# A change to a kernel

A Trainium2 kernel in Tile for eight cores. Each change is traced through the code before it is run; then its result is given, and at the end why.

## The inputs

From the reference program:

~~~python
D_MODEL = 2048
BATCH = 1
SEQ = 256
DEPTH = 2
MIX_WIDTH = D_MODEL
RWKV_WIDTH = MIX_WIDTH // 2
RWKV_HEAD = 64
RWKV_HEADS = RWKV_WIDTH // RWKV_HEAD
DECAY_LORA = 64
ICLR_LORA = 64
VRES_LORA = 32
GATE_LORA = 128
ATTN_WIDTH = MIX_WIDTH - RWKV_WIDTH
ATTN_HEAD = 128
ATTN_HEADS = ATTN_WIDTH // ATTN_HEAD
MOBA_BLOCK = 256
MOBA_TOPK = 3
QUERY_CHUNK = 16
ROPE_THETA = 10000.0
D_FF = 4 * D_MODEL
NORM_EPS = 1e-6
LNX_EPS = 64e-5
N_SHIFT = 3 * RWKV_WIDTH + DECAY_LORA + ICLR_LORA + GATE_LORA
N_IN = N_SHIFT + 3 * ATTN_WIDTH
kernel_name = 'hybrid_rwkv7_moba_sandwich'
_drawn_inputs = setup_float32
def setup_float32(seed: int = 0) -> dict:
    key = jax.random.key(0)
    ks = iter(jax.random.split(key, 32))
    nrm = lambda shape, scale: jax.random.normal(next(ks), shape, jnp.float32) * scale
    gain = lambda shape: 1.0 + nrm(shape, 0.05)
    unif = lambda shape: jax.random.uniform(next(ks), shape, jnp.float32)
    L, Lv, C = DEPTH, DEPTH - 1, RWKV_WIDTH
    return {
        'x': nrm((BATCH, SEQ, D_MODEL), 1.0),
        'norm_mix_pre': gain((L, D_MODEL)),
        'norm_mix_post': gain((L, D_MODEL)),
        'norm_mlp_pre': gain((L, D_MODEL)),
        'norm_mlp_post': gain((L, D_MODEL)),
        'w_in': nrm((L, D_MODEL, N_IN), D_MODEL ** -0.5),
        'w_in_vres': nrm((Lv, D_MODEL, VRES_LORA), D_MODEL ** -0.5),
        'shift_mu': unif((L, N_SHIFT)),
        'shift_mu_vres': unif((Lv, VRES_LORA)),
        'decay_w0': nrm((L, C), 0.5),
        'decay_w2': nrm((L, DECAY_LORA, C), 0.5 * DECAY_LORA ** -0.5),
        'iclr_a0': nrm((L, C), 0.5),
        'iclr_a2': nrm((L, ICLR_LORA, C), 0.5 * ICLR_LORA ** -0.5),
        'vres_v0': nrm((Lv, C), 0.5),
        'vres_v2': nrm((Lv, VRES_LORA, C), 0.5 * VRES_LORA ** -0.5),
        'gate_g2': nrm((L, GATE_LORA, C), GATE_LORA ** -0.5),
        'k_k': 0.85 + nrm((L, C), 0.05),
        'k_a': gain((L, C)),
        'r_k': nrm((L, RWKV_HEADS, RWKV_HEAD), 0.1),
        'lnx_gain': gain((L, C)),
        'lnx_bias': nrm((L, C), 0.01),
        'w_out': nrm((L, MIX_WIDTH, D_MODEL), MIX_WIDTH ** -0.5),
        'w_up': nrm((L, D_MODEL, D_FF), D_MODEL ** -0.5),
        'w_down': nrm((L, D_FF, D_MODEL), D_FF ** -0.5),
    }
def setup_float32(seed=0):
    import zlib
    import numpy as np
    out = dict(_drawn_inputs(seed))
    spreads = {}
    factors = {'k_k': 4.206, 'lnx_bias': 5.364}
    for name, (base, spread) in spreads.items():
        noise = np.random.default_rng([zlib.crc32(name.encode()), seed]).standard_normal(out[name].shape)
        drawn = base * np.exp(spread * noise) if base else spread * noise
        out[name] = __import__('jax').numpy.asarray(drawn.astype(out[name].dtype))
    for name, factor in factors.items():
        out[name] = (out[name] * factor).astype(out[name].dtype)
    return out
def setup_inputs():
    return {k: jnp.asarray(v).astype(jnp.bfloat16) for k, v in setup_float32(0).items()}
~~~

## The kernel

This version passes the check below. Parts that the changes do not touch are left out, as marked.

~~~python
import math
import numpy as np
import ml_dtypes
import concourse.bass as bass
import concourse.tile as tile
from concourse import mybir
BF = mybir.dt.bfloat16
F32 = mybir.dt.float32
I32 = mybir.dt.int32
AF = mybir.ActivationFunctionType
ALU = mybir.AluOpType
PSUM = bass.MemoryType.PSUM
PE_NS = 66
GROUPS = [list(range(8))]
DEPTH = 2
LOGW = math.exp(-0.5)
MESH = ("core_a", "core_b", "hbm")
RING = 30
PLANS = []
BONUS = (0, 2000, 4000, 6000, 8000, 10000, 12000, 15000, 18000)
PHASE = 1873
TRIES = 100
INFLIGHT = 2500
SHARE = {
    "xg_0": "c1024_0_0",
    "qk0_0": "c1024_0_0",
    "sc0_0": "c1024_0_0",
    "og_0": "c1024_0_0",
    "u00_0": "c1024_0_0",
    "xg_1": "c1024_0_1",
    "qk1_1": "c1024_0_1",
    "sc1_1": "c1024_0_1",
    "og_1": "c1024_0_1",
    "u10_1": "c1024_0_1",
    "sm00_0": "c1024_1_0",
    "xgp_0": "c1024_1_0",
    "u01_0": "c1024_1_0",
    "sm01_1": "c1024_1_1",
    "xgp_1": "c1024_1_1",
    "u11_1": "c1024_1_1",
    "sm10_0": "c1024_2_0",
    "ogg_0": "c1024_2_0",
    "sm11_1": "c1024_2_1",
    "ogg_1": "c1024_2_1",
    "sg_0": "c2048_0_0",
    "ob00_0": "c2048_0_0",
    "relu_0": "c2048_0_0",
    "sg_1": "c2048_0_1",
    "ob10_1": "c2048_0_1",
    "relu_1": "c2048_0_1",
    "h0_0": "c256_0_0",
    "lo10_0": "c256_0_0",
    "sqk_0": "c256_0_0",
    "va0_0": "c256_0_0",
    "gsg0_0": "c256_0_0",
    "ya0_0": "c256_0_0",
    "h0_1": "c256_0_1",
    "lo11_1": "c256_0_1",
    "sqk_1": "c256_0_1",
    "va1_1": "c256_0_1",
    "gsg1_1": "c256_0_1",
    "ya1_1": "c256_0_1",
    "h1_0": "c256_1_0",
    "lt00_0": "c256_1_0",
    "sa0_0": "c256_1_0",
    "yr0_0": "c256_1_0",
    "vd0_0": "c256_1_0",
    "h1_1": "c256_1_1",
    "lt01_1": "c256_1_1",
    "sa1_1": "c256_1_1",
    "y51_1": "c256_1_1",
    "yr1_1": "c256_1_1",
    "vd1_1": "c256_1_1",
    "hs00_0": "c256_2_0",
    "lt10_0": "c256_2_0",
    "y50_0": "c256_2_0",
    "hs01_1": "c256_2_1",
    "lt11_1": "c256_2_1",
    "hs10_0": "c256_3_0",
    "vb0_0": "c256_3_0",
    "qr0_0": "c256_3_0",
    "rk20_0": "c256_3_0",
    "gs0_0": "c256_3_0",
    "hs11_1": "c256_3_1",
    "vb1_1": "c256_3_1",
    "qr1_1": "c256_3_1",
    "rk21_1": "c256_3_1",
    "sb_1": "c256_3_1",
    "junk_0": "c512_0_0",
    "lo_0": "c512_0_0",
    "gd0_0": "c512_0_0",
    "pe0_0": "c512_0_0",
    "pT0_0": "c512_0_0",
    "b10_0": "c512_0_0",
    "ee_0": "c512_0_0",
    "xo_0": "c512_0_0",
    "vf0_0": "c512_13_0",
    "vd2_0": "c512_13_0",
    "vdd_0": "c512_19_0",
    "vn_0": "c512_19_0",
    "lo_1": "c512_1_1",
    "gd1_1": "c512_1_1",
    "pe1_1": "c512_1_1",
    "pT1_1": "c512_1_1",
    "b11_1": "c512_1_1",
    "qa_1": "c512_5_1",
    "k21_1": "c512_5_1",
    "bb1_1": "c512_5_1",
    "kn_1": "c512_6_1",
    "r1_1": "c512_6_1",
    "qa_0": "c512_8_0",
    "k20_0": "c512_8_0",
    "vf1_1": "c512_8_1",
    "vd2_1": "c512_8_1",
    "kn_0": "c512_9_0",
    "kr1_0": "c512_9_0",
    "junk_1": "c516_0_1",
    "zm1w_1": "c516_0_1",
    "te_1": "c516_0_1",
    "zm1g_1": "c516_0_1",
    "zm1k_1": "c516_0_1",
    "cs1_1": "c516_0_1",
    "rn_1": "c516_0_1",
    "ar1_1": "c516_0_1",
    "ee_1": "c516_0_1",
    "zm1x_1": "c516_0_1",
    "xo_1": "c516_0_1",
    "Pm1_1": "c516_3_1",
    "pn1_1": "c516_3_1",
    "lgg1_1": "c516_3_1",
    "v1_1": "c516_3_1",
    "cs0_0": "c516_5_0",
    "rn_0": "c516_5_0",
    "ar0_0": "c516_5_0",
    "ge_0": "c516_5_0",
    "pn0_0": "c516_5_0",
    "lgg0_0": "c516_5_0",
    "Qm0_0": "c516_7_0",
    "bb0_0": "c516_7_0",
    "v0_0": "c516_7_0",
    "te_0": "c520_2_0",
    "k0_0": "c520_2_0",
    "r0_0": "c520_2_0",
    "gb0_0": "c520_2_0",
    "st1_0": "c520_2_0",
    "k1_1": "c520_2_1",
    "zm1r_1": "c520_2_1",
    "zm1v_1": "c520_2_1",
    "ge_1": "c520_2_1",
    "gb1_1": "c520_2_1",
    "vdd_1": "c520_2_1",
    "vn_1": "c520_2_1",
}
class Op:
    __slots__ = ("eng", "fn", "dur", "lat", "acc", "deps", "succ", "prio", "start", "end", "idx", "nd", "ready", "a", "coll", "seg", "q", "after", "name", "st", "order")
    def __init__(self, eng, fn, dur, lat, acc):
        self.eng, self.fn, self.dur, self.lat, self.acc = eng, fn, dur, lat, acc
        self.deps, self.succ = {}, []
        self.seg, self.q, self.after = 0, None, []
        self.st = -1
        self.coll = None
def _box(ap):
    size = mybir.dt.size(ap.dtype)
    pat = list(ap.ap)
    row = pat[0][0]
    off = ap.offset
    p0, f0 = (off // row, off % row) if row else (0, off)
    ext = sum((n - 1) * st for st, n in pat[1:]) + 1
    if ap.space == PSUM:
        return ap.tensor.name, 0, 128, 0, 2048
    return ap.tensor.name, p0, p0 + pat[0][1], f0 * size, (f0 + ext) * size
class Planner:
    LAT = {"PE": 195, "DVE": 150, "ACT": 165, "POOL": 100, "DMA": 930, "X": 450, "SP": 650}
    def __init__(self):
        self.ops = []
        self.prev = {}
        self.slots = {}
        self.cur = -1
        self.seg = 0
        self.born = {}
    def track(self, key, bufs, t):
        self.born[t.name] = len(self.ops)
        lst = self.slots.setdefault(key, [])
        if len(lst) >= bufs:
            self.prev[t.name] = lst[-bufs]
        lst.append(t.name)
    def add(self, eng, fn, dur, reads, writes):
        op = Op(eng, fn, dur, self.LAT[eng], [(_box(a), False) for a in reads] + [(_box(a), True) for a in writes])
        op.st = self.cur
        op.seg = self.seg
        self.ops.append(op)
        return op
    def dep(self, op, on, lat):
        if on is not op:
            op.deps[on] = max(op.deps.get(on, 0), lat)
    def lat(self, a, b):
        if a.eng == b.eng == "PE":
            return 0
        if a.eng == b.eng:
            return {"DVE": 127, "ACT": 127}.get(a.eng, a.lat)
        return a.lat
    def link(self):
        hist = {}
        first = {}
        bank = {}
        for op in self.ops:
            for (nm, p0, p1, f0, f1), wr in op.acc:
                h = hist.setdefault(nm, [])
                if nm in self.prev:
                    first.setdefault(nm, []).append(op)
                for (q0, q1, g0, g1, o, w) in h:
                    if op.eng == o.eng == "PE" and f1 == g1 == 2048:
                        continue
                    if (wr or w) and q0 < p1 and p0 < q1 and g0 < f1 and f0 < g1:
                        raw = w and not (wr and o.eng == op.eng == "PE")
                        self.dep(op, o, self.lat(o, op) if raw or o.eng != op.eng else 0)
            for (nm, p0, p1, f0, f1), wr in op.acc:
                h = hist[nm]
                if wr:
                    h[:] = [e for e in h if not (p0 <= e[0] and e[1] <= p1 and f0 <= e[2] and e[3] <= f1)]
                h.append((p0, p1, f0, f1, op, wr))
            if op.eng == "PE":
                nm = next(x[0] for x, wr in op.acc if wr)
                if nm in bank:
                    self.dep(op, bank[nm], op.deps.get(bank[nm], 0))
                bank[nm] = op
        users = {}
        for op in self.ops:
            for (nm, *_), wr in op.acc:
                users.setdefault(nm, set()).add(op)
        for nm, ops in first.items():
            for o in users.get(self.prev[nm], ()):
                for op in ops:
                    self.dep(op, o, self.lat(o, op) if o.eng != op.eng else 0)
    def plan(self):
        self.link()
        for i, op in enumerate(self.ops):
            op.idx = i
            op.nd = len(op.deps)
            op.ready = 0.0
        for op in self.ops:
            for d in op.deps:
                d.succ.append(op)
        order, stack = [], [o for o in self.ops if o.nd == 0]
        while stack:
            o = stack.pop()
            order.append(o)
            for c in o.succ:
                c.nd -= 1
                if c.nd == 0:
                    stack.append(c)
        assert len(order) == len(self.ops), "cycle"
        for o in reversed(order):
            o.prio = o.dur + max([c.deps[o] + c.prio for c in o.succ], default=0)
        def cost(v):
            self.simulate(v)
            return max(o.end for o in self.ops)
        rng = np.random.default_rng(1)
        best = min((cost(v), v) for v in [(b,) * 4 for b in BONUS])
        def search(best, tries):
            for _ in range(tries):
                v = list(best[1])
                lo = int(rng.integers(4))
                hi = int(rng.integers(lo, 4)) + 1
                d = float(rng.choice([-1, 1])) * float(rng.choice([300, 1000, 3000, 8000]))
                v[lo:hi] = [x + d for x in v[lo:hi]]
                c = cost(tuple(v))
                if c < best[0]:
                    best = (c, tuple(v))
            return best
        def holds(best):
            self.simulate(best[1])
            trigs = sorted((o for o in self.ops if o.coll is not None and o.coll[1]), key=lambda o: o.start)
            for t in trigs:
                self.simulate(best[1])
                late = [o for o in self.ops if o.q is not None and o.q.eng == "SP" and t.end + 400 < o.end and o.q.start < t.end]
                if not late:
                    continue
                q = min(late, key=lambda o: o.q.start).q
                if t in q.deps:
                    continue
                q.deps[t] = 60
                t.succ.append(q)
                try:
                    c = cost(best[1])
                except AssertionError:
                    c = float("inf")
                if c <= best[0]:
                    best = (c, best[1])
                    q.after.append(t)
                else:
                    del q.deps[t]
                    t.succ.remove(q)
            return best
        best = search(best, TRIES)
# ... lines 296 to 300 left out
    def simulate(self, bonus):
        for o in self.ops:
            o.nd = len(o.deps)
            o.ready = 0.0
            o.order = o.prio + (bonus[o.seg] if o.st == 0 else 0)
        ticks = []
        cand = {}
        free = {}
        held, opened, closed = None, [], set()
        def push(o):
            e = "DMA" if o.eng == "X" else o.eng
            cand.setdefault(e, []).append(o)
            free.setdefault(e, 0.0)
        for o in self.ops:
            if o.nd == 0:
                push(o)
        done, seq = [], 0
        while True:
            best = None
            for e, lst in cand.items():
                if not lst:
                    continue
                pool = lst
                if e == "POOL" and (held is not None or len(opened) >= 2 and opened[-2] not in closed):
                    pool = [o for o in lst if o.coll is None or o.coll[1]]
                if not pool:
                    continue
                t = max(free[e], min(o.ready for o in pool))
                if best is None or t < best[0]:
                    best = (t, e, pool)
            if best is None:
                break
            t, e, pool = best
            if e == "DMA":
                o = min(pool, key=lambda o: (o.ready, o.idx))
            else:
                o = max((o for o in pool if o.ready <= t), key=lambda o: (o.order, -o.idx))
            cand[e].remove(o)
            dur = o.dur
            if e == "PE":
                k = int((t + PHASE) / 3413.33)
                while len(ticks) <= k:
                    ticks.append(0.0)
                hot = k > 0 and ticks[k - 1] >= 3060
                full = hot and not (k > 1 and ticks[k - 2] >= 3060)
                dur *= 0.81 if full else 1.0 if hot else 1.62
                ticks[k] += o.dur / 66 * 128
            o.start, o.end = t, t + dur
            free[e] = o.end
            if o.coll is not None:
                ex, kind = o.coll
                if kind == 0:
                    held = ex
                    opened.append(ex)
                if kind & 2 and held is ex:
                    held = None
                if kind & 4:
                    closed.add(ex)
            done.append((o.start, seq, o))
            seq += 1
            for c in o.succ:
                c.nd -= 1
                c.ready = max(c.ready, o.end + c.deps[o])
                if c.nd == 0:
                    push(c)
        assert len(done) == len(self.ops), (len(done), len(self.ops))
        done.sort(key=lambda d: d[:2])
        return [o for _, _, o in done]
class Rec:
    def __init__(self, pl, eng, real):
        self._pl, self._eng, self._real = pl, eng, real
    def __getattr__(self, m):
        fn = getattr(self._real, m)
        def rec(*a, **k):
            aps = [x for x in list(a) + list(k.values()) if isinstance(x, bass.AP)]
            out = k["out"] if "out" in k else a[0]
            writes = [out] + ([k["accum_out"]] if "accum_out" in k else [])
            reads = [x for x in aps if not any(x is w for w in writes)]
            n = out.free_size()
            f4 = out.dtype == F32 or any(x.dtype == F32 for x in reads)
            if self._eng == "PE":
                dur = 66 * n / 128
                if any(x.dtype == F32 for x in reads):
                    dur = max(2 * dur, 213)
                if m == "matmul" and not k.get("start"):
                    reads = reads + [out]
            elif self._eng == "DVE":
                dur = 66 + 1.04 * n * (1 if f4 else 0.5)
                if m == "scalar_tensor_tensor":
                    dur = 130 + 1.04 * n
                if m == "tensor_tensor_scan":
                    dur = 130 + 2.08 * n
                if m == "reduce_max":
                    dur = 66 + 1.04 * reads[0].free_size()
                if m == "bn_stats":
                    dur = 131
            elif self._eng == "POOL":
                dur = {"memset": 30, "tensor_copy": 95 + 1.05 * n}.get(m, 95 + 2.5 * n)
            else:
                dur = (52 if m == "copy" else 94) + 0.83 * n
                if "accum_out" in k:
                    dur += 93
                if isinstance(k.get("scale"), bass.AP) or isinstance(k.get("bias"), bass.AP):
                    dur += 93
            self._pl.add(self._eng, lambda: fn(*a, **k).ins.name, dur, reads, writes)
        return rec
def input_shard_spec():
    return {
        "w_up": (None, None, MESH),
        "w_down": (None, MESH, None),
        "decay_w0": (None, MESH),
        "decay_w2": (None, None, MESH),
        "iclr_a0": (None, MESH),
        "iclr_a2": (None, None, MESH),
        "vres_v0": (None, MESH),
        "vres_v2": (None, None, MESH),
        "gate_g2": (None, None, MESH),
        "k_k": (None, MESH),
        "k_a": (None, MESH),
        "r_k": (None, MESH, None),
        "lnx_gain": (None, MESH),
        "lnx_bias": (None, MESH),
    }
def _const_arrays():
    bf = ml_dtypes.bfloat16
    s = np.arange(128)[:, None]
# ... lines 427 to 429 left out
    c = {}
    c["ident"] = np.eye(128, dtype=np.float32).astype(bf)
    c["identf"] = np.eye(128, dtype=np.float32)
    c["msc"] = np.concatenate([strict, incl, strict, incl], axis=1).astype(bf)
    lv = []
    for b in (1, 2, 4, 8, 16, 32, 64):
        m = (s // (2 * b) == t // (2 * b)) & (t % (2 * b) < b) & (s % (2 * b) >= b)
        lv.append(m.astype(np.float32) + np.eye(128, dtype=np.float32))
    c["mlv"] = np.concatenate(lv, axis=1).astype(bf)
    c["mca"] = np.where(s >= t, 0.0, -1e30).astype(np.float32)
# ... lines 440 to 451 left out
    groups = {
        "pf": (np.float32, [("b8", b8)]),
        "pb": (bf, [("ident", c["ident"])]),
        "qm": (bf, [("mlv", c["mlv"])]),
        "qb": (bf, [("hd", hd), ("msc", c["msc"]), ("m0", np.concatenate([ml0, ml0.T], axis=1)), ("bh", bh), ("ii", ii)]),
        "qf": (np.float32, [("identf", c["identf"]), ("cos", c["cos"]), ("sin", c["sin"]), ("mca", c["mca"])]),
    }
    c = {}
    for g, (dt, items) in groups.items():
        c[g] = (np.concatenate([v.astype(dt) for _, v in items], axis=1), [(k, v.shape[1]) for k, v in items])
    return c
def kernel(tc, ins, outs):
    nc = tc.nc
    pl = Planner()
    V, S, T = Rec(pl, "DVE", nc.vector), Rec(pl, "ACT", nc.scalar), Rec(pl, "PE", nc.tensor)
    G = Rec(pl, "POOL", nc.gpsimd)
    Sync = mybir.DependencyInfo(mybir.DependencyClass.Sync, mybir.DependencyReason.DATA)
    out = outs[0]
    x_in = ins["x"][:, :, :].rearrange("b s d -> (b s) d")
    out2 = out[:, :, :].rearrange("b s d -> (b s) d")
    pid = nc.sync.partition_id()
    from contextlib import ExitStack
    with ExitStack() as es:
        cp = es.enter_context(tc.tile_pool(name="const", bufs=1))
        wp = es.enter_context(tc.tile_pool(name="ring", bufs=RING))
        gp = es.enter_context(tc.tile_pool(name="gath", bufs=1))
        sp = es.enter_context(tc.tile_pool(name="work", bufs=1))
        pp = es.enter_context(tc.tile_pool(name="psum", bufs=1, space=PSUM))
        cur = [0]
        def alloc(pool, shape, dt, tag, bufs, name):
            t = pool.tile(shape, dt, tag=tag, bufs=bufs, name=name)
            pl.track((id(pool), tag), bufs, t[:].tensor)
            return t
        def bank(hf, tag, dt=F32):
            return alloc(pp, [128, 512 if dt == F32 else 1024], dt, f"{tag}_{hf}", 1, f"{tag}_{hf}")
        def wk(shape, dt, tag, bufs=None):
            if bufs is None:
                bufs = 2 if shape[-1] <= 8 else 1
            t = f"{tag}_{cur[0]}"
            return alloc(sp, shape, dt, SHARE.get(t, t), 1 if t in SHARE else bufs, tag)
        def ring(shape, name):
            return alloc(wp, shape, BF, "w", RING, name)
        def dma(eng, out, in_, after=None):
            box = {}
            def issue():
                d = eng.dma_start(out=out, in_=in_)
                box["ins"] = d.ins
                if after is not None:
                    tc.add_manual_dep(d.ins, after[1]["ins"].name, Sync, reason="bounded prefetch")
                for t in op.q.after:
                    tc.add_manual_dep(d.ins, t.name, Sync, reason="exchange first")
            n = out.nbytes() / 330 * (2 if in_.ap[-1][1] * 2 < 512 else 1)
            if eng is nc.sync:
                q = pl.add("SP", lambda: None, 390, [], [])
                op = pl.add("DMA", issue, max(n, 4), [], [out])
                if len(spq) > 0:
                    pl.dep(q, spq[-1], 0)
                spq.append(q)
            else:
                q = pl.add("ACT", issue, 392, [], [out])
                op = pl.add("DMA", lambda: None, max(n, 4), [], [out])
                pl.dep(q, actq[-1], 0) if actq else None
                actq.append(q)
            pl.dep(op, q, 650)
            op.q = q
            if len(alld) >= 8:
                pl.dep(q, alld[-8], 930)
            alld.append(op)
            if after is not None:
                pl.dep(q, after[0], 930)
                pl.dep(op, after[0], 0)
            if eng is nc.sync and dmas:
                pl.dep(op, dmas[-1], 0)
            if eng is nc.sync:
                dmas.append(op)
            return op, box
        dmas = []
        spq = [pl.add("SP", lambda: None, 1060, [], [])]
        actq = []
        alld = []
        last_x = {}
        class Exchange:
            def __init__(self, stream, dsts, hows, early=None):
                self.n, self.dsts, self.hows, self.stream = 0, dsts, hows, stream
                def issue():
                    self.cm = tc.collective(replica_groups=GROUPS, shared_outs=[d[:] for d in dsts], sems=len(dsts), stream=f"s{stream}")
                    self.cc = self.cm.__enter__()
                self.open = pl.add("POOL", issue, 130, [], [d[:] for d in dsts])
                self.open.coll = (self, 0)
                for x in last_x.get(stream, []):
                    pl.dep(self.open, x, 500)
                last_x[stream] = []
                if early is not None:
                    pl.dep(self.open, early, early.lat)
                self.ready = pl.add("X", lambda: None, 0, [], [])
                pl.dep(self.ready, self.open, 400)
            def send(self, src):
                i, d, how = self.n, self.dsts[self.n], self.hows[self.n]
                self.n += 1
                def issue():
                    inc = self.cc.remote_dma_broadcast_einops(d[:], src, remote_sem=self.cc.sems[i], **how)
                    self.cc.wait_inc(self.cc.sems[i], inc, acquire=[d[:]])
                    name = self.cc.last_trigger.ins.name
                    if i == 1:
                        self.cm.__exit__(None, None, None)
                    return name
                trig = pl.add("POOL", issue, 100, [src], [])
                trig.coll = (self, 1 | 2 * (i == 1) | 4 * (self.n == len(self.dsts)))
                pl.dep(trig, self.prev if i else self.ready, 0 if i else 500)
                self.prev = trig
                x = pl.add("X", lambda: None, 730, [src], [d[:]])
                pl.dep(x, trig, 400)
                last_x[self.stream].append(x)
                return x
        ca = _const_arrays()
        cdram = {k: nc.inline_tensor(v[0], name="c_" + k) for k, v in ca.items()}
        C = {}
        def load_const(g, eng):
            arr, items = ca[g]
            t = cp.tile(list(arr.shape), F32 if arr.dtype == np.float32 else BF, name="k_" + g)
            dma(eng, t[:], cdram[g][:, :])
            o = 0
            for k, n in items:
                C[k] = t[:, o:o + n]
                o += n
        X = {}
        XS = {}
        gains = {}
        def load_gain(name, l, eng):
            g = cp.tile([128, 256], BF, name=f"g_{name}{l}")
            src = ins[name][l, :].rearrange("(q e) -> q e", q=8).unsqueeze(0).to_broadcast((16, 8, 256))
            dma(eng, g[:], src)
            gains[name, l] = g
        xb = [cp.tile([128, 256], BF, name=f"xb{hf}") for hf in range(2)]
        def load_x(hf):
            src = x_in[bass.ds(pid * 16 + hf * 128, 16), :].rearrange("t (q e) -> (t q) e", q=8)
            dma(nc.sync, xb[hf][:], src)
        prow = cp.tile([22, 128], BF, name="prow")
# ... lines 590 to 596 left out
        def ring_dma(dst, src):
            k, t = len(chain) - 1, 0.0
            while k >= 0 and t + chain[k][0].dur < INFLIGHT:
                t += chain[k][0].dur
                k -= 1
            chain.append(dma(nc.sync, dst, src, chain[min(k, len(chain) - 2)] if k >= 0 and len(chain) > 1 else None))
        W = {}
        def load_lora(l):
            for i in range(2):
                t = ring([128, 8, 256], "wl")
                ring_dma(t[:], ins["w_in"][l, i * 1024:(i + 1) * 1024, 3072:3328].rearrange("(c p) n -> p c n", p=128))
                W[l, "lora", i] = t
            if l == 1:
                W[l, "vres"] = ring([128, 16, 128], "wvres")
                G.memset(W[l, "vres"][:, :, 32:128], 0.0)
                ring_dma(W[l, "vres"][:, :, 0:32], ins["w_in_vres"][0, :, :].rearrange("(c p) n -> p c n", p=128))
        def load_col(l, nm):
            off = dict(r=0, k=1024, v=2048, q=3328, ka=4352, va=5376)[nm]
            t = ring([128, 16, 128], "wi")
            n = 1 if l == 0 else 4
            for j in range(n):
                ch = slice(j * 16 // n, (j + 1) * 16 // n)
                ring_dma(t[:, ch, :], ins["w_in"][l, j * 2048 // n:(j + 1) * 2048 // n, bass.ds(pid * 128 + off, 128)].rearrange("(c p) n -> p c n", p=128))
            W[l, nm] = t
        def load_out(l):
            for i in range(2):
                t = ring([128, 2048], "wo")
                for j in range(2):
                    cs = slice(j * 1024, j * 1024 + 1024)
                    ring_dma(t[:, cs], ins["w_out"][l, bass.ds(pid * 128 + i * 1024, 128), cs])
                W[l, "out", i] = t
        def load_mlp(l):
            for i in range(8):
                t = ring([128, 2, 1024], "wu")
                for j in range(2):
                    ring_dma(t[:, j, :], ins["w_up"][l, i * 256 + j * 128:i * 256 + j * 128 + 128, :])
                W[l, "up", i] = t
            for i in range(8):
                t = ring([128, 2048], "wd")
                for j in range(2):
                    cs = slice(j * 1024, j * 1024 + 1024)
                    ring_dma(t[:, cs], ins["w_down"][l, i * 128:(i + 1) * 128, cs])
                W[l, "dn", i] = t
        load_lora(0)
        D = nc.sync
        mu3 = ins["shift_mu"][:, 0:3072].rearrange("l (i n) -> l i n", i=3)
        dma(D, prow[0:6, :], mu3[:, :, bass.ds(pid * 128, 128)])
        dma(D, prow[6:10, :], ins["shift_mu"][:, 3072:3328].rearrange("l (i n) -> l i n", i=2))
        for r0, k in ((10, "decay_w0"), (12, "iclr_a0"), (14, "k_k"), (16, "k_a")):
            dma(D, prow[r0:r0 + 2, :], ins[k][:, :])
        dma(D, prow[18:20, :], ins["r_k"][:, :, :].rearrange("l h n -> l (h n)"))
        dma(D, prow[20:21, :], ins["vres_v0"][:, :])
        dma(D, prow[21:22, 0:32], ins["shift_mu_vres"][:, :])
        lw2 = cp.tile([128, 2, 2, 128], BF, name="lw2")
        G.memset(lw2[:], 0.0)
        dma(D, lw2[0:64, 0, :, :], ins["decay_w2"][:, :, :].rearrange("l k n -> k l n"))
        dma(D, lw2[64:128, 1, :, :], ins["iclr_a2"][:, :, :].rearrange("l k n -> k l n"))
        load_col(0, "k")
        load_const("qb", D)
# ... lines 656 to 661 left out
        g2 = cp.tile([128, 2, 128], BF, name="g2")
        dma(D, g2[:], ins["gate_g2"][:, :, :].rearrange("l k n -> k l n"))
        v2 = cp.tile([32, 128], BF, name="v2")
        dma(D, v2[:], ins["vres_v2"][0, :, :])
        lnx = cp.tile([128, 4, 128], BF, name="lnx")
        dma(D, lnx[:, 0:2, :], ins["lnx_gain"][:, :].unsqueeze(0).to_broadcast((128, 2, 128)))
        dma(D, lnx[:, 2:4, :], ins["lnx_bias"][:, :].unsqueeze(0).to_broadcast((128, 2, 128)))
        load_out(0)
        for k in ("norm_mix_post", "norm_mlp_pre", "norm_mlp_post"):
# ... lines 671 to 680 left out
        ident, identf = C["ident"], C["identf"]
        onesf = cp.tile([128, 128], F32, name="onesf")
        G.memset(onesf[:], 1.0)
        pv = cp.tile([128, 22], F32, name="pv")
        dv = cp.tile([128, 9], F32, name="dv")
        om = cp.tile([128, 22], F32, name="om")
        rkb = cp.tile([128, 2, 2], BF, name="rkb")
        def params():
            pt = bank(1, "m", BF)
            T.transpose(pt[:, 0:22], prow[:], ident[0:22, 0:22])
            V.tensor_copy(pv[:], pt[:, 0:22])
            V.tensor_scalar(dv[:, 0:4], pv[:, 10:14], -1.0, None, ALU.mult)
            V.tensor_scalar(dv[:, 4:5], pv[:, 20:21], -1.0, None, ALU.mult)
            V.tensor_scalar(om[:], pv[:], -1.0, 1.0, ALU.mult, ALU.add)
            for l in range(2):
                V.tensor_scalar(rkb[:, l, :], C["hd"], pv[:, 18 + l:19 + l], None, ALU.mult)
        ep = cp.tile([128, 4], F32, name="ep")
        for j, val in enumerate((1e-6, 64e-5, -math.log(2048.0))):
            G.memset(ep[:, j:j + 1], val)
        MEAN = 1.0 / 2048.0
        GG = {}
        def gain_product(kind, l):
            a, b = ("norm_mix_post", "norm_mlp_pre") if kind == "mix" else ("norm_mlp_post", "norm_mix_pre")
            p = cp.tile([128, 256], F32, name=f"gg{kind}{l}")
            G.tensor_tensor(p[:], gains[a, l][:], gains[b, l if kind == "mix" else l + 1][:], ALU.mult)
            GG[kind, l] = p
        def row_total(hf, sq, n):
            ps = bank(hf, "m")
            for j in range(n):
                T.matmul(ps[:, 0:1], lhsT=C["b8"], rhs=sq[:, j:j + 1], start=j == 0, stop=j == n - 1)
            return ps[:, 0:1]
        def log_mean(ps, tag, scale=MEAN):
            t = wk([128, 1], F32, tag)
            S.activation(t[:], ps, AF.Ln, bias=ep[:, 0:1], scale=scale)
            return t
        def gathered(hf):
            return [alloc(gp, [128, 8, 128], BF, f"g{hf}{i}", 1, f"g{hf}{i}") for i in range(2)]
        AG = dict(repeat="R p f -> S p R f")
        RS = dict(rearrange="R (S t) (q e) -> S (t q) R e", sizes=dict(t=16, q=8))
        def reduction(hf, early, last=False):
            rc = [alloc(gp, [128, 8, 128], BF, f"rc{hf}{i}", 1, f"rc{hf}{i}") for i in range(2)]
            nx = [ring([128, 8, 256], f"xo{hf}")] if last else gathered(hf)
            return Exchange(hf, rc + nx, [RS, RS, AG, AG], early)
        def send_h(hf, h, ex):
            hs = [wk([128, 8, 16], BF, f"hs{i}{hf}") for i in range(2)]
            for i in range(2):
                ps = bank(hf, "z" + str(i), BF)
                T.transpose(ps[:, 0:128], h[i][:], ident[:])
                (V.tensor_copy if i else S.copy)(hs[i][:].rearrange("p q t -> p t q"), ps[:, 0:128].rearrange("p (t q) -> p t q", q=8))
                ex.send(hs[i][:].rearrange("p q t -> p (q t)"))
            return ex.dsts[ex.n - 2:ex.n]
        def scaled_send(hf, xg, sq, ex):
            rs = wk([128, 1], F32, "rs")
            S.activation(rs[:], log_mean(row_total(hf, sq, 1), "l1")[:], AF.Exp, scale=-0.5)
            h = [wk([128, 128], BF, f"h{i}") for i in range(2)]
            S.activation(h[0][:], xg[:, 0:128], AF.Copy, scale=rs[:])
            V.tensor_scalar(h[1][:], xg[:, 128:256], rs[:], None, ALU.mult)
            return send_h(hf, h, ex)
        def first_norm(hf):
            xs = wk([128, 1], F32, "xs")
            junk = wk([128, 256], BF, "junk")
            S.activation(junk[:], xb[hf][:], AF.Square, accum_out=xs[:])
            xg = wk([128, 256], F32, "xg")
            V.tensor_tensor(xg[:], xb[hf][:], gains["norm_mix_pre", 0][:], ALU.mult)
            X[hf] = xb[hf]
            return scaled_send(hf, xg, xs, ex0)
# ... lines 747 to 805 left out
        def mm16(dst, wget, g):
            for c in range(16):
                T.matmul(dst, lhsT=wget(2 * (c % 8) + c // 8), rhs=g[c // 8][:, :, (c % 8) * 16:(c % 8) * 16 + 16], start=c == 0, stop=c == 15)
        def cols(w, n):
            i, q0 = n // 2, 4 * (n % 2)
            return w[:].rearrange("p (q i e) -> p q i e", q=8, i=2)[:, q0:q0 + 4, i, :]
        VF = {}
        ST = {}
        ZM = {}
        KR = {}
        VT = {}
        Gt = {}
        def shift(l, hf, name, src, mc, dt, tag, rows=128):
            zm = wk([128, 129], F32, f"zm{hf}{name}")
            if hf == 0:
                G.memset(zm[0:rows, 0:1], 0.0)
            else:
                G.tensor_copy(zm[0:rows, 0:1], ZM[l, name][0:rows, 128:129])
            ZM[l, name] = zm
            S.activation(zm[0:rows, 1:129], src, AF.Copy, scale=pv[0:rows, mc:mc + 1])
            o = wk([128, 128], dt, tag)
            V.scalar_tensor_tensor(o[0:rows, :], src, om[0:rows, mc:mc + 1], zm[0:rows, 0:128], ALU.mult, ALU.add)
            return o
        def mix(l, hf):
# ... lines 830 to 900 left out
            LT, TU = [], []
# ... lines 902 to 907 left out
                V.tensor_tensor(lt[:], pz[:, 0:128], C["msc"][:, 0:128], ALU.mult)
# ... lines 909 to 934 left out
            E = SIDE[l, hf]
# ... lines 936 to 957 left out
            def cent(h):
                c0, c1 = 64 * h, 64 * h + 64
                V.scalar_tensor_tensor(ee[:, c0:c1], py[:, c0:c1], mv[:, h, 0:1], E["lgg"][:, c0:c1], ALU.subtract, ALU.mult)
# ... lines 961 to 987 left out
        AT = {}
        SIDE = {}
        def mm_attn_q(l, hf, g):
            AT[hf] = bank(hf, "m")
            mm16(AT[hf][:, 0:128], lambda c: W[l, "q"][:, c, :], g)
        def mm_attn_kv(l, hf, g):
            mm16(AT[hf][:, 128:256], lambda c: W[l, "ka"][:, c, :], g)
            mm16(AT[hf][:, 256:384], lambda c: W[l, "va"][:, c, :], g)
            qk = wk([128, 256], F32, f"qk{hf}")
            S.copy(qk[:], AT[hf][:, 0:256])
            va = wk([128, 128], BF, f"va{hf}")
            S.copy(va[:], AT[hf][:, 256:384])
            AT[hf] = (qk, va)
        def side(l, hf, L):
# ... lines 1002 to 1004 left out
            E = {}
# ... lines 1006 to 1021 left out
            SM = [None, None]
            E["SM"] = SM
            def scores(h):
                a, z = 64 * h, 64 * h + 64
                ps = bank(hf, "n")
                T.matmul(ps[:, 0:128], lhsT=bk[a:z, 0:128], rhs=ar[a:z, 128:256], start=True, stop=True)
                T.matmul(ps[:, 128:384], lhsT=bk[a:z, 128:256], rhs=ar[a:z, :], start=True, stop=True)
                sm = wk([128, 384], BF, f"sm{h}{hf}")
                V.tensor_tensor(sm[:], ps[:, 0:384], C["msc"][:, 128:512], ALU.mult)
                SM[h] = sm
            scores(0)
            scores(1)
            ptk = bank(hf, "n", BF)
            T.transpose(ptk[:, 0:128], vb[:], ident[:])
            nt = 1
            if hf == 0:
                T.transpose(ptk[:, 128:256], bk[:, 0:128], ident[:])
                T.transpose(ptk[:, 256:384], bk[:, 128:256], ident[:])
                nt = 3
            tk = wk([128, 3, 128], BF, f"tk{hf}")
# ... lines 1042 to 1047 left out
            pvt = bank(hf, "m", BF)
            T.transpose(pvt[:, 0:128], va[:], ident[:])
            S.copy(VT[l][:, hf, :], pvt[:, 0:128])
            rcs = wk([128, 2, 128], F32, f"rcs{hf}")
# ... lines 1052 to 1061 left out
            psc = bank(hf, "m")
            T.matmul(psc[:, 0:n], lhsT=qr[:], rhs=KR[l][:, 0:n], start=True, stop=True)
            sc = wk([128, 256], F32, f"sc{hf}")
            V.tensor_tensor(sc[:, t0:t0 + 128], psc[:, t0:t0 + 128], C["mca"], ALU.add)
# ... lines 1066 to 1077 left out
            pgt = bank(hf, "n")
            T.matmul(pgt[:, 0:128], lhsT=gsg[:], rhs=g2[:, l, :], start=True, stop=True)
            T.matmul(pgt[:, 128:130], lhsT=rk2[:], rhs=rkb[:, l, :], start=True, stop=True)
            gb = wk([128, 130], F32, f"gb{hf}")
            S.copy(gb[:], pgt[:, 0:130])
# ... lines 1083 to 1087 left out
            for i in range(hf + 1):
                T.transpose(ppt[:, i * 128:(i + 1) * 128], pn[:, i * 128:(i + 1) * 128], ident[:])
            pT = wk([128, 256], BF, f"pT{hf}")
            S.copy(pT[:, 0:n], ppt[:, 0:n])
# ... lines 1092 to 1109 left out
            if hf == 1:
                sb = wk([128, 128], BF, "sb")
                G.memset(sb[:], 0.0)
                for h in range(2):
                    a, zz = 64 * h, 64 * h + 64
                    G.tensor_scalar(sb[a:zz, a:zz], ST[l][a:zz, a:zz], L["Qm"][a:zz, 0:1], None, ALU.mult)
                T.matmul(pg[:, 0:128], lhsT=ar[:, 0:128], rhs=sb[:], start=True, stop=False, skip_group_check=True)
            E["sb"] = sb
            for h in range(2):
                T.matmul(pg[:, 64 * h:64 * h + 64], lhsT=SM[h][:, 128:256], rhs=tk[:, 0, 64 * h:64 * h + 64],
                         start=hf == 0, stop=True, skip_group_check=True)
            gs = wk([128, 128], BF, f"gs{hf}")
            S.copy(gs[:], pg[:, 0:128])
            E["gs"] = gs
        def mlp(l, hf):
            g = Gt[hf]
            u = [wk([128, 4, 128], BF, f"u{hf}{n}") for n in range(2)]
            for n in range(2):
                a = bank(hf, ("m", "n")[n])
                for j in range(4):
                    jj = n * 4 + j
                    mm16(a[:, j * 128:(j + 1) * 128], lambda c: W[l, "up", c // 2][:, c % 2, jj * 128:(jj + 1) * 128], g)
                r = wk([128, 512], F32, "relu")
                V.tensor_scalar(r[:], a[:], 0.0, None, ALU.max)
                S.activation(u[n][:].rearrange("p j t -> p (j t)"), r[:], AF.Square)
            ob = [wk([128, 1024], BF, f"ob{hf}{i}") for i in range(2)]
            for n in range(4):
# ... lines 1137 to 1140 left out
                if n == 0:
                    rx = reduction(hf, pl.ops[-1], l == DEPTH - 1)
                if n % 2:
                    rx.send(ob[n // 2][:])
            reduce_norm(hf, rx, "mlp", l)
        def stream(hf):
            for l in range(DEPTH):
                pl.seg = 2 * l
                mix(l, hf)
                pl.seg = 2 * l + 1
                mlp(l, hf)
        pl.add("ACT", lambda: nc.scalar.preload_act_table_set("natural_log_exp_and_others"), 100, [], [ep[:]])
        ex0 = Exchange(0, gathered(0) + gathered(1), [AG] * 4)
        for hf in range(2):
            cur[0] = pl.cur = hf
            Gt[hf] = first_norm(hf)
        params()
        for l in range(DEPTH):
            gain_product("mix", l)
        gain_product("mlp", 0)
        for hf in range(2):
            cur[0] = pl.cur = hf
            stream(hf)
        ET = mybir.EngineType
        plan = pl.plan()
        PLANS.append((plan, pl))
        with tc.manual_schedule(engines={ET.PE, ET.Activation, ET.DVE, ET.Pool}):
            for op in plan:
                op.name = op.fn()
~~~

## The check

Each version is built for the chip and then run in the instruction-level simulator with its race detector on. The run must end, and the outputs must be finite and agree with the reference within bounds. A version can fail by a data race, a semaphore race, a deadlock, NaN or inf, wrong values, a read of memory that it has not written, or a refusal by the build. The simulator fills memory that was never written with NaN and refuses most reads of bytes that still belong to an earlier tile. Tile gives a tile its slot at its first write; tiles of one tag take their slots in the order in which the code first writes them, while other ready work may be reordered; a deadlock over slots is found when the kernel is built. The race detector takes semaphore waits and drains, with what follows from them, as order. Queue order serves between TensorE's matmuls and transposes, except in the row-tile case below; on another engine it does not order a compute instruction's write after an earlier compute instruction's read, whatever the distance. It also counts as data races, when nothing orders them, two engines on one PSUM bank and 32-partition quadrant, reads included; two matmuls from different row tiles of one tiling mode into one bank and quadrant; and two Pool instructions in which different Q7 cores both read or both write the same 16 partitions, the cores being counted from each operand's start partition. A wait on an engine's compute instruction covers its earlier compute instructions. Most reads of SBUF or PSUM bytes last written under another tensor's name are refused, padding included.

## Change 1, to the kernel above

~~~diff
--- before.py
+++ after.py
@@ -15,148 +15,20 @@
 DEPTH = 2
 LOGW = math.exp(-0.5)
 MESH = ("core_a", "core_b", "hbm")
-RING = 30
+RING = 12
 PLANS = []
 BONUS = (0, 2000, 4000, 6000, 8000, 10000, 12000, 15000, 18000)
 PHASE = 1873
 TRIES = 100
 INFLIGHT = 2500
-SHARE = {
-    "xg_0": "c1024_0_0",
-    "qk0_0": "c1024_0_0",
-    "sc0_0": "c1024_0_0",
-    "og_0": "c1024_0_0",
-    "u00_0": "c1024_0_0",
-    "xg_1": "c1024_0_1",
-    "qk1_1": "c1024_0_1",
-    "sc1_1": "c1024_0_1",
-    "og_1": "c1024_0_1",
-    "u10_1": "c1024_0_1",
-    "sm00_0": "c1024_1_0",
-    "xgp_0": "c1024_1_0",
-    "u01_0": "c1024_1_0",
-    "sm01_1": "c1024_1_1",
-    "xgp_1": "c1024_1_1",
-    "u11_1": "c1024_1_1",
-    "sm10_0": "c1024_2_0",
-    "ogg_0": "c1024_2_0",
-    "sm11_1": "c1024_2_1",
-    "ogg_1": "c1024_2_1",
-    "sg_0": "c2048_0_0",
-    "ob00_0": "c2048_0_0",
-    "relu_0": "c2048_0_0",
-    "sg_1": "c2048_0_1",
-    "ob10_1": "c2048_0_1",
-    "relu_1": "c2048_0_1",
-    "h0_0": "c256_0_0",
-    "lo10_0": "c256_0_0",
-    "sqk_0": "c256_0_0",
-    "va0_0": "c256_0_0",
-    "gsg0_0": "c256_0_0",
-    "ya0_0": "c256_0_0",
-    "h0_1": "c256_0_1",
-    "lo11_1": "c256_0_1",
-    "sqk_1": "c256_0_1",
-    "va1_1": "c256_0_1",
-    "gsg1_1": "c256_0_1",
-    "ya1_1": "c256_0_1",
-    "h1_0": "c256_1_0",
-    "lt00_0": "c256_1_0",
-    "sa0_0": "c256_1_0",
-    "yr0_0": "c256_1_0",
-    "vd0_0": "c256_1_0",
-    "h1_1": "c256_1_1",
-    "lt01_1": "c256_1_1",
-    "sa1_1": "c256_1_1",
-    "y51_1": "c256_1_1",
-    "yr1_1": "c256_1_1",
-    "vd1_1": "c256_1_1",
-    "hs00_0": "c256_2_0",
-    "lt10_0": "c256_2_0",
-    "y50_0": "c256_2_0",
-    "hs01_1": "c256_2_1",
-    "lt11_1": "c256_2_1",
-    "hs10_0": "c256_3_0",
-    "vb0_0": "c256_3_0",
-    "qr0_0": "c256_3_0",
-    "rk20_0": "c256_3_0",
-    "gs0_0": "c256_3_0",
-    "hs11_1": "c256_3_1",
-    "vb1_1": "c256_3_1",
-    "qr1_1": "c256_3_1",
-    "rk21_1": "c256_3_1",
-    "sb_1": "c256_3_1",
-    "junk_0": "c512_0_0",
-    "lo_0": "c512_0_0",
-    "gd0_0": "c512_0_0",
-    "pe0_0": "c512_0_0",
-    "pT0_0": "c512_0_0",
-    "b10_0": "c512_0_0",
-    "ee_0": "c512_0_0",
-    "xo_0": "c512_0_0",
-    "vf0_0": "c512_13_0",
-    "vd2_0": "c512_13_0",
-    "vdd_0": "c512_19_0",
-    "vn_0": "c512_19_0",
-    "lo_1": "c512_1_1",
-    "gd1_1": "c512_1_1",
-    "pe1_1": "c512_1_1",
-    "pT1_1": "c512_1_1",
-    "b11_1": "c512_1_1",
-    "qa_1": "c512_5_1",
-    "k21_1": "c512_5_1",
-    "bb1_1": "c512_5_1",
-    "kn_1": "c512_6_1",
-    "r1_1": "c512_6_1",
-    "qa_0": "c512_8_0",
-    "k20_0": "c512_8_0",
-    "vf1_1": "c512_8_1",
-    "vd2_1": "c512_8_1",
-    "kn_0": "c512_9_0",
-    "kr1_0": "c512_9_0",
-    "junk_1": "c516_0_1",
-    "zm1w_1": "c516_0_1",
-    "te_1": "c516_0_1",
-    "zm1g_1": "c516_0_1",
-    "zm1k_1": "c516_0_1",
-    "cs1_1": "c516_0_1",
-    "rn_1": "c516_0_1",
-    "ar1_1": "c516_0_1",
-    "ee_1": "c516_0_1",
-    "zm1x_1": "c516_0_1",
-    "xo_1": "c516_0_1",
-    "Pm1_1": "c516_3_1",
-    "pn1_1": "c516_3_1",
-    "lgg1_1": "c516_3_1",
-    "v1_1": "c516_3_1",
-    "cs0_0": "c516_5_0",
-    "rn_0": "c516_5_0",
-    "ar0_0": "c516_5_0",
-    "ge_0": "c516_5_0",
-    "pn0_0": "c516_5_0",
-    "lgg0_0": "c516_5_0",
-    "Qm0_0": "c516_7_0",
-    "bb0_0": "c516_7_0",
-    "v0_0": "c516_7_0",
-    "te_0": "c520_2_0",
-    "k0_0": "c520_2_0",
-    "r0_0": "c520_2_0",
-    "gb0_0": "c520_2_0",
-    "st1_0": "c520_2_0",
-    "k1_1": "c520_2_1",
-    "zm1r_1": "c520_2_1",
-    "zm1v_1": "c520_2_1",
-    "ge_1": "c520_2_1",
-    "gb1_1": "c520_2_1",
-    "vdd_1": "c520_2_1",
-    "vn_1": "c520_2_1",
-}
+SHARE = {}
 class Op:
-    __slots__ = ("eng", "fn", "dur", "lat", "acc", "deps", "succ", "prio", "start", "end", "idx", "nd", "ready", "a", "coll", "seg", "q", "after", "name", "st", "order")
+    __slots__ = ("eng", "fn", "dur", "lat", "acc", "deps", "succ", "prio", "start", "end", "idx", "nd", "ready", "a", "coll", "seg", "q", "after", "fill", "bank", "wait", "reads", "name", "st", "order")
     def __init__(self, eng, fn, dur, lat, acc):
         self.eng, self.fn, self.dur, self.lat, self.acc = eng, fn, dur, lat, acc
         self.deps, self.succ = {}, []
         self.seg, self.q, self.after = 0, None, []
+        self.fill, self.bank, self.wait = 0, None, None
         self.st = -1
         self.coll = None
 def _box(ap):
@@ -170,13 +42,15 @@
         return ap.tensor.name, 0, 128, 0, 2048
     return ap.tensor.name, p0, p0 + pat[0][1], f0 * size, (f0 + ext) * size
 class Planner:
-    LAT = {"PE": 195, "DVE": 150, "ACT": 165, "POOL": 100, "DMA": 930, "X": 450, "SP": 650}
+    LAT = {"PE": 195, "DVE": 150, "ACT": 165, "POOL": 100, "DMA": 930, "X": 600, "SP": 650}
     def __init__(self):
         self.ops = []
         self.prev = {}
         self.slots = {}
         self.cur = -1
         self.seg = 0
+        self.filling = True
+        self.fresh = {}
         self.born = {}
     def track(self, key, bufs, t):
         self.born[t.name] = len(self.ops)
@@ -234,6 +108,9 @@
                     self.dep(op, o, self.lat(o, op) if o.eng != op.eng else 0)
     def plan(self):
         self.link()
+        for op in self.ops:
+            if op.bank is not None:
+                op.wait = [d for d in op.deps if not any(w and b[0] in op.reads for b, w in d.acc)]
         for i, op in enumerate(self.ops):
             op.idx = i
             op.nd = len(op.deps)
@@ -338,6 +215,18 @@
             cand[e].remove(o)
             dur = o.dur
             if e == "PE":
+                o.fill = 0
+                if self.filling and o.bank is not None and t - free[e] > 600:
+                    u = max([free[e], t - 5000] + [d.end + o.deps[d] for d in o.wait])
+                    while u + 700 < t:
+                        k = int((u + PHASE) / 3413.33)
+                        while len(ticks) <= k:
+                            ticks.append(0.0)
+                        hot = k > 0 and ticks[k - 1] >= 3060
+                        n = 264 * (0.81 if hot else 1.62)
+                        ticks[k] += 512
+                        u += n
+                        o.fill += 1
                 k = int((t + PHASE) / 3413.33)
                 while len(ticks) <= k:
                     ticks.append(0.0)
@@ -402,7 +291,10 @@
                     dur += 93
                 if isinstance(k.get("scale"), bass.AP) or isinstance(k.get("bias"), bass.AP):
                     dur += 93
-            self._pl.add(self._eng, lambda: fn(*a, **k).ins.name, dur, reads, writes)
+            op = self._pl.add(self._eng, lambda: fn(*a, **k).ins.name, dur, reads, writes)
+            if self._eng == "PE":
+                op.bank = self._pl.fresh.pop(out.tensor.name, None)
+                op.reads = [x.tensor.name for x in reads]
         return rec
 def input_shard_spec():
     return {
@@ -483,7 +375,10 @@
             pl.track((id(pool), tag), bufs, t[:].tensor)
             return t
         def bank(hf, tag, dt=F32):
-            return alloc(pp, [128, 512 if dt == F32 else 1024], dt, f"{tag}_{hf}", 1, f"{tag}_{hf}")
+            t = alloc(pp, [128, 512 if dt == F32 else 1024], dt, f"{tag}_{hf}", 1, f"{tag}_{hf}")
+            if dt == F32:
+                pl.fresh[t[:].tensor.name] = t
+            return t
         def wk(shape, dt, tag, bufs=None):
             if bufs is None:
                 bufs = 2 if shape[-1] <= 8 else 1
@@ -500,7 +395,7 @@
                     tc.add_manual_dep(d.ins, after[1]["ins"].name, Sync, reason="bounded prefetch")
                 for t in op.q.after:
                     tc.add_manual_dep(d.ins, t.name, Sync, reason="exchange first")
-            n = out.nbytes() / 330 * (2 if in_.ap[-1][1] * 2 < 512 else 1)
+            n = out.nbytes() / 180 if in_.ap[-1][1] * 2 < 512 else out.nbytes() / 330
             if eng is nc.sync:
                 q = pl.add("SP", lambda: None, 390, [], [])
                 op = pl.add("DMA", issue, max(n, 4), [], [out])
@@ -1166,4 +1061,6 @@
         PLANS.append((plan, pl))
         with tc.manual_schedule(engines={ET.PE, ET.Activation, ET.DVE, ET.Pool}):
             for op in plan:
+                for _ in range(op.fill):
+                    nc.tensor.matmul(op.bank[:, 0:512], lhsT=ident[:], rhs=C["msc"], start=True, stop=True)
                 op.name = op.fn()
~~~

### Trace

**Step 1. The hunks in order.**
- `RING = 12`: tag "w" of pool "ring", 4 KiB slots, falls from 30 slots to 12. `SHARE = {}`: every work tile gets its own tag.
- `Op` gains `fill`, `bank`, `wait` and `reads`.
- `LAT["X"]` becomes 600. `filling = True` and `fresh = {}` are added to the planner.
- `plan` computes `op.wait`; `simulate` counts `o.fill` for PE ops after an idle gap.
- `Rec` records `op.bank` and `op.reads` on PE ops.
- `bank` registers fp32 PSUM tiles in `fresh`.
- The DMA cost for short runs changes.
- The emission loop issues `op.fill` matmuls into `op.bank[:, 0:512]`, reading `ident` and `C["msc"]`.

**Step 2. Space.** The ring gives back 18 × 4096 = 73728 bytes per partition. Unsharing adds, per class, members minus groups. c1024 has 20 members in 6 groups, at most 14336. c2048 has 6 in 2, 8192. c256 adds 30 × 256 = 7680. c512 adds 19 × 512 = 9728. c516 adds 20 × 516 = 10320. c520 adds 10 × 520 = 5200. The sum is about 55.5 KB, below the bytes returned by a wide margin.

**Step 3. Do unshared tags remove an order?** `wk` returns `SHARE.get(t, t)` with `1 if t in SHARE else bufs`. The listed tiles are wider than 8 columns, so their default is also one buffer. Each new tag is a subset of an old one. Distinct tags have distinct bytes, so the only waits lost are slot waits that no longer concern one memory.

**Step 4. Ring of 12: can the slots form a cycle?** Layer 0 holds lora 0-1, six columns 2-7, out 8-9, up 10-17 and dn 18-25, if the left-out calls follow the use order. Layer 1 then has lora 26-27, vres 28, columns 29-34, out 35-36, up 37-44 and dn 45-52; xo0 is 53 and xo1 is 54.
- First reuse: tile 12 waits for lora tile 0, whose last user is half 1's `mix(0)`. That needs half 0's `mix(0)`, whose tiles are 0-9. It closes.
- Middle: dn7, tile 25, waits for tile 13, which is up3, last read by half 1's `mlp(0)` up phase. That phase does not need half 0's down phase.
- Tile 30 waits for dn0, tile 18, which half 1's `mlp(0)` releases. Half 0's `mix(1)` is delayed, but half 1's layer 0 needs nothing from half 0's layer 1.
- Tile 28 is first written by `G.memset(W[l, "vres"][:, :, 32:128], 0.0)`, and now waits for tile 16. `link` gives it that edge, so the planned Pool order respects it.
- Last: xo0 waits for tile 41, layer 1's up4. The opening in half 0's last `reduction` therefore follows half 1's up phase, which does not need that exchange.

`link` makes every access to a tile depend on all users of `self.prev[nm]`, so at each planned first write one earlier tile is finished. No cycle shows in the printed lines.

**Step 5. Op fields.** `op.wait` is formed only where `op.bank is not None`, and only PE ops get a bank, with `op.reads` set beside it. `T.matmul` and `T.transpose` pass `out` as AP, so `out.tensor.name` exists. BF banks never enter `fresh`. The field accesses are sound.

**Step 6. Is the filler legal as an instruction?** `lhsT=ident[:]` is [128,128] bf16. `msc` is four 128-column masks, [128,512] bf16. The output is 512 fp32, exactly one bank, which the Trainium skill's PSUM page allows for one matmul. Row tile and partitions are full. It closes.

**Step 7. Does the filler spoil the bank?** It runs with `start=True` and sets the bits of all 512 columns. The real first op is also a start: `start=j == 0`, `start=c == 0`, and for `pg` on half 1 the `sb` matmul with `start=True`. By the PSUM page a `first_mm` matmul clears the bits of the whole bank over the quadrants written, so later groups overwrite or add as before. Both instructions are on TensorE, in program order. Earlier users of the bank are ordered by Tile, since the filler is the new tile's first write.

**Step 8. Who writes `msc` before the first filler?** `op.wait` drops dependencies that write what the real op reads, and contains nothing for `C["msc"]` or `ident`. The fillers are not planner ops, so `link` never sees their reads. Their place in the program is just before `op.fn()`.

The first fp32-bank PE op is in `first_norm(0)` → `scaled_send` → `row_total`: `T.matmul(ps[:, 0:1], lhsT=C["b8"], rhs=sq[:, j:j + 1], ...)`. `ps = bank(hf, "m")` is fresh, so `op.bank` is set. Its inputs are the square sum of `xb[0]`, and `b8`, in group "pf". The calls that load x and "pf" are left out; their place among lines 590 to 596, straight after `load_x` and `prow`, is likely but not printed.

Under that place: the SP op ends at 1060, an x load queues for 390, 650 passes, 65536/330 ≈ 199 ns of data follow, then 930 of latency. That is near 3.2 µs. The Square activation takes about 0.4 µs plus 165. `row_total` starts around 4 to 5 µs, a few SP loads ahead included.

**Step 9. Does a gap count there?** `free["PE"]` is 0.0, so `t - free[e] > 600`. This bank has no earlier user, so `u` starts at max(0, t − 5000). Each trip adds 264 × 1.62 ≈ 428. At t = 4000 the trips are at u = 0, 428, 856, …, while u + 700 < 4000: eight fillers. `filling` is set to True and no hunk turns it off.

**Step 10. When is "qb" issued?** `load_const("qb", D)` is printed after `load_lora(0)` (2 loads), two `prow` loads, four parameter rows, `r_k`, `vres_v0`, `shift_mu_vres`, two `lw2` loads and `load_col(0, "k")`. That is 14 loads before it, besides x, pf and pb. SP gives 1060 + 15 × 390 + 650 ≈ 7.6 µs at least. `pl.dep(op, dmas[-1], 0)` also chains the data: two lora loads at 524288/330 ≈ 1589 ns, and the k column at 524288/180 ≈ 2913 ns. The qb DMA therefore starts near 9 µs or later.

The `issue` function of a sync DMA runs at its DMA op's place in the plan. The plan is sorted by start, so the eight fillers are emitted before any write to `k_qb`. Nothing orders a read behind a write that the program has not yet issued; the later DMA can only follow the read. The tile does not even have a slot then. The read finds bytes never written.

**Step 11. Remaining places.** `LAT["X"]` and the DMA cost only shift planned times and the prefetch distance; `ring_dma` still bounds `k` by `len(chain) - 2`. Lines left out of `plan`, `side` and `mlp` are not guessed at.

**Step 12. Weighing.** Space, ring slots and PSUM state close. The fault met first is the filler's read of `C["msc"]`, ahead of the qb load on any plan in which x is loaded early. The remaining doubt is the left-out place of the x and pf loads. The forecast is a refused read of unwritten memory at the first fillers.

Verdict before the run: it reads memory that it has not written, or goes out of bounds (chance of passing: 17 in 100).

### Result

The version read memory that it had not written, or went out of bounds.

~~~text
concourse.bass_interp.WorkerFailure: Worker process crashed during simulation: 1 (exit code 1), 2 (exit code 1), 3 (exit code 1), 4 (exit code 1), 5 (exit code 1), 6 (exit code 1), 7 (exit code 1)
Worker 1 raised RuntimeError: Attempt to read data for sbuf tensor k_qb_121 (id: 16) accessed memory that's uninitialized
(The other workers' errors are in this exception's `raised`, and on stderr.)
~~~

## Trying a fix

Steps 8 to 10 found it: `k_qb_121` is the tile of `load_const("qb", D)` holding `C["msc"]`, read by fillers emitted before that load. Fillers need to start after every writer of `msc` and of `ident`; gating the count keeps real matmuls undelayed.

~~~diff
--- before.py
+++ after.py
@@ -51,4 +51,5 @@
         self.seg = 0
         self.filling = True
+        self.gate = []
         self.fresh = {}
         self.born = {}
@@ -181,4 +182,5 @@
             o.ready = 0.0
             o.order = o.prio + (bonus[o.seg] if o.st == 0 else 0)
+            o.end = float("inf")
         ticks = []
         cand = {}
@@ -218,5 +220,5 @@
                 o.fill = 0
                 if self.filling and o.bank is not None and t - free[e] > 600:
-                    u = max([free[e], t - 5000] + [d.end + o.deps[d] for d in o.wait])
+                    u = max([free[e], t - 5000] + [d.end + o.deps[d] for d in o.wait] + [d.end + d.lat for d in self.gate])
                     while u + 700 < t:
                         k = int((u + PHASE) / 3413.33)
@@ -1058,4 +1060,6 @@
             stream(hf)
         ET = mybir.EngineType
+        operands = (ident.tensor.name, C["msc"].tensor.name)
+        pl.gate = [o for o in pl.ops if any(w and b[0] in operands for b, w in o.acc)]
         plan = pl.plan()
         PLANS.append((plan, pl))
~~~

An unplanned load has `end` infinite, so `u + 700 < t` fails and no filler is counted. Otherwise the loads start before the filler's place in the sorted plan, and Tile can order the read behind them. No bytes or dependencies are added. What remains is a fault hidden so far: the ring of 12, or a filler sharing a bank with the 64-row matmuls in `scores`. Both looked sound in the printed lines. Chance of passing: 77 in 100.

The patched version passed the check.

The run confirms that the gated count closes the refused read, and that ring, slots and banks pass with it; the patched version was not run on a chip. The patch cures the fault: the loads of both operands are emitted before any filler, and Tile can order the reads behind them. It gives up the fillers of idle gaps that end before those loads have landed. No hunk was tested alone, and no other place shows the slip.

## Why change 1 failed

The message names the refusal: a read of bytes never written. Tile can make a read wait only on writes already issued in the program. Before the change every TensorE instruction went through `Rec`, so `link` gave it an edge on the load of each operand, and the plan kept the load ahead. The filler is called directly and has no such edge.

On a chip the products would be discarded: by the PSUM page, the real op's `first_mm` clears the bank's bits and overwrites its own columns. So only the checker objects; not run.

The trace in hindsight. Steps 8 to 10 decided it.

Step 2's counts hold: c512 has 28 entries in 9 groups, c516 has 24 in 4, and the six classes together add at most 55456 bytes before padding, well below 73728.

Step 8 rested on left-out lines for x and pf, and said so; the result settles that early fillers preceded qb. Step 4 assumed an order of left-out calls; the first run's reaching simulation shows that the build found no slot deadlock, and the patched version's pass agrees.

To carry over. When instructions are emitted outside a planner that orders the rest, check for each operand that its load comes earlier in the emitted program at the first place where one can be inserted, since Tile cannot make a read wait for a write that has not yet been issued.
